# A change to a kernel

A Trainium2 kernel in raw Bass. Each change is traced through the code before it is run; then its result is given, and at the end why.

## The inputs

From the reference program:

~~~python
D_MODEL = 1024
BATCH = 1
SEQ = 256
DEPTH = 2
N_META = 16
CHUNK = 128
RET_HEADS = 8
RET_DK = D_MODEL // (2 * RET_HEADS)
RET_DV = 2 * RET_DK
SB_HEADS = 8
SB_DH = D_MODEL // (2 * SB_HEADS)
D_FF = ((8 * D_MODEL // 3 + 255) // 256) * 256
ROPE_BASE = 10000.0
EPS = 1e-6
COL_SIZES = [RET_HEADS * RET_DK, RET_HEADS * RET_DK, RET_HEADS * RET_DV, RET_HEADS * RET_DV,
             SB_HEADS * SB_DH, SB_HEADS * SB_DH, SB_HEADS * SB_DH, D_MODEL, D_MODEL]
D_IN = int(sum(COL_SIZES))
SPLITS = [int(s) for s in np.cumsum(COL_SIZES)[:-1]]
kernel_name = "hybrid_retention_stickbreaking_macaron"
_drawn_inputs = setup_inputs
def setup_inputs(seed: int = 0) -> dict:
    key = jax.random.key(seed)
    ks = jax.random.split(key, 20)
    f32 = jnp.float32
    def w(k, shape, fan_in):
        return jax.random.normal(k, shape, f32) * fan_in ** -0.5
    def gain(k, shape):
        return 1.0 + 0.01 * jax.random.normal(k, shape, f32)
    return {
        "x": jax.random.normal(ks[0], (BATCH, SEQ, D_MODEL), f32),
        "meta": jax.random.normal(ks[1], (N_META, D_MODEL), f32),
        "ffn1_norm": gain(ks[2], (DEPTH, D_MODEL)),
        "ffn1_w_gu": w(ks[3], (DEPTH, D_MODEL, 2 * D_FF), D_MODEL),
        "ffn1_w_down": w(ks[4], (DEPTH, D_FF, D_MODEL), D_FF),
        "mix_norm": gain(ks[5], (DEPTH, D_MODEL)),
        "w_in": w(ks[6], (DEPTH, D_MODEL, D_IN), D_MODEL),
        "ret_gn": gain(ks[7], (DEPTH, RET_HEADS * RET_DV)),
        "w_ret_proj": w(ks[8], (DEPTH, RET_HEADS * RET_DV, D_MODEL), RET_HEADS * RET_DV),
        "w_sb_proj": w(ks[9], (DEPTH, SB_HEADS * SB_DH, D_MODEL), SB_HEADS * SB_DH),
        "w_out": w(ks[10], (DEPTH, D_MODEL, D_MODEL), D_MODEL),
        "ffn2_norm": gain(ks[11], (DEPTH, D_MODEL)),
        "ffn2_w_gu": w(ks[12], (DEPTH, D_MODEL, 2 * D_FF), D_MODEL),
        "ffn2_w_down": w(ks[13], (DEPTH, D_FF, D_MODEL), D_FF),
        "final_norm": gain(ks[14], (D_MODEL,)),
    }
def setup_inputs(seed=0):
    import zlib
    import numpy as np
    out = dict(_drawn_inputs(seed))
    spreads = {}
    factors = {'ffn1_norm': 7.91, 'mix_norm': 5.114, 'ret_gn': 8.0, 'ffn2_norm': 8.0, 'final_norm': 5.756}
    for name, (base, spread) in spreads.items():
        noise = np.random.default_rng([zlib.crc32(name.encode()), seed]).standard_normal(out[name].shape)
        drawn = base * np.exp(spread * noise) if base else spread * noise
        out[name] = __import__('jax').numpy.asarray(drawn.astype(out[name].dtype))
    for name, factor in factors.items():
        out[name] = (out[name] * factor).astype(out[name].dtype)
    return out
~~~

## The kernel

This version passes the check below. Parts that the changes do not touch are left out, as marked.

~~~python
from contextlib import ExitStack
import concourse.bass as bass
import numpy as np
from concourse import mybir
F32 = mybir.dt.float32
F32R = mybir.dt.float32r
ALU = mybir.AluOpType
ACT = mybir.ActivationFunctionType
P = 128
D = 1024
DEPTH = 2
N_META = 16
SEQ = 256
T = N_META + SEQ
HEADS = 8
DK = 64
DV = 128
# ... lines 18 to 20 left out
FC = D_FF // P
# ... lines 22 to 25 left out
TOK = [(0, P), (P, P), (2 * P, T - 2 * P)]
TAIL, TAIL0 = T - 2 * P, 2 * P
TILES = TOK[:2]
SEG = [0, T]
# ... lines 30 to 33 left out
U_Q, U_K, U_V, U_G, U_SK, U_SV, U_GB, U_Y = 0, 2, 4, 8, 12, 14, 22, 26
U_SQ = [16, 17]
# ... lines 36 to 38 left out
Y_STEPS = [(j, kind, pr, half) for j, (kind, pr) in enumerate(Y_UNITS) for half in range(2 if kind == "r" else 1)]
Y_BANKS = [0, 2, 4]
S_Y = 2 * U_Y
# ... lines 42 to 45 left out
PER_LAYER = 2 * FFN + MIX
UNITS = U_Y - U_V + len(Y_UNITS)
PAIRS = DC // 2
# ... lines 49 to 54 stand in the diff
C_ONES, C_IDENT, C_NEG, C_CUM, C_ALL, C_NEG_TAIL, C_CUM_TAIL, C_LAST = (P * i for i in range(8))
SQUARES = 8 * P
def trunk(nc, stream, h_in, gains, gn_gains, tables, squares, h_out):
    with ExitStack() as ctx:
        def sb(name, shape, dt=F32):
            return ctx.enter_context(nc.sbuf_tensor(name, shape, dt))
        def sem(name):
            return ctx.enter_context(nc.semaphore(name))
# ... lines 63 to 65 left out
        h = sb("h", [P, DC, T])
        xh = sb("xh", [P, DC, T], F32R)
        xl = sb("xl", [P, DC, T], F32R)
# ... lines 69 to 82 stand in the diff
        sums_tail = sb("sums_tail", [P, P])
        ro_tail = sb("ro_tail", [P, P])
        so_tail = sb("so_tail", [P, P])
        sv = sb("sv", [P, 2, D // 2])
        rv_cols = sb("rv_cols", [P, HEADS, TAIL])
        sv_cols = sb("sv_cols", [P, HEADS // 2, 2, TAIL])
# ... lines 89 to 113 left out
        sp_hi, sp_lo = (g[:, FC - 2:FC, :].rearrange("p a t -> p (a t)")[:, 0:SCORES] for g in (gh, gl))
# ... lines 115 to 117 left out
        key_tail = ssq[:, :, :].rearrange("p a t -> p (a t)")[:, 0:4 * P]
        sa_tail, sp_tail = ms[:, 0:P], ms[:, P:2 * P]
        sp_tail_hi, sp_tail_lo = (g[:, MERGE_C + 1, 0:P] for g in (gh, gl))
        staged = rv_gb[:, 0:SQUARES - C_NEG]
        bank = ctx.enter_context(nc.psum_tensor("bank", [P, 8, 512], F32))
# ... lines 123 to 129 left out
        def twice(ap, q0):
            return ap[:, q0:T].unsqueeze(1).to_broadcast([P, 2, T - q0])
        def pair(n, q0):
            return bank[:, n:n + 2, q0:T]
        def first_query(l):
# ... lines 135 to 142 stand in the diff
            return 0 if U_K <= u < U_G or U_SK <= u < U_SV + 2 else qf
        def evicted(l, u):
            return l * UNITS + (u - U_V + 1)
# ... lines 146 to 149 left out
        raw_ready = [sem(f"raw_ready{i}") for i in range(RING)]
        hi_ready, lo_ready, piece_done = sem("hi_ready"), sem("lo_ready"), sem("piece_done")
        gains_in, gn_gains_in, table_in, squares_in = sem("gains_in"), sem("gn_gains_in"), sem("table_in"), sem("squares_in")
        h_loaded = [sem(f"h_loaded{p}") for p in range(PAIRS)]
        pads_ready, masks_ready, out_stored = sem("pads_ready"), sem("masks_ready"), sem("out_stored")
        scaled_out, out_ready, last_out = sem("scaled_out"), sem("out_ready"), sem("last_out")
        h_new, x_scaled, xh_ready, x_ready = sem("h_new"), sem("x_scaled"), sem("xh_ready"), sem("x_ready")
        sq_ready, ssq_added, ssum_done = sem("sq_ready"), sem("ssq_added"), sem("ssum_done")
        ms_ready, rms_ready, r_ready = sem("ms_ready"), sem("rms_ready"), sem("r_ready")
        gate_scaled, gate_act, up_gated = sem("gate_scaled"), sem("gate_act"), sem("up_gated")
        g_val, gh_ready, g_ready = sem("g_val"), sem("gh_ready"), sem("g_ready")
        unit_evicted, swapped, rot_cos, rot_sin, rotated = sem("unit_evicted"), sem("swapped"), sem("rot_cos"), sem("rot_sin"), sem("rotated")
        r_rotary, v_summed = sem("r_rotary"), sem("v_summed")
        v_turned, v_ready, rg_ready, sig_ready = sem("v_turned"), sem("v_ready"), sem("rg_ready"), sem("sig_ready")
        ret_scores, ret_decayed, ret_o, ro_ready = sem("ret_scores"), sem("ret_decayed"), sem("ret_o"), sem("ro_ready")
        rs_ready, rs_split, ret_var = sem("rs_ready"), sem("rs_split"), sem("ret_var")
        ln_ready, rr_ready, rn_ready, gated, rh_ready, ret_ready = (sem("ln_ready"), sem("rr_ready"), sem("rn_ready"),
                                                                  sem("gated"), sem("rh_ready"), sem("ret_ready"))
        z_done, sa_step, sp_made, sp_ready = sem("z_done"), sem("sa_step"), sem("sp_made"), sem("sp_ready")
        cum_done, pa_ready = sem("cum_done"), sem("pa_ready")
        sbo_done, sbh_ready, sb_ready = sem("sbo_done"), sem("sbh_ready"), sem("sb_ready")
        ret_tail_scores, ret_tail_decayed, ret_tail_o, ro_tail_ready = (sem("ret_tail_scores"), sem("ret_tail_decayed"),
                                                                        sem("ret_tail_o"), sem("ro_tail_ready"))
        z_tail_done, sa_tail_step, sp_tail_made, sp_tail_ready = (sem("z_tail_done"), sem("sa_tail_step"),
                                                                  sem("sp_tail_made"), sem("sp_tail_ready"))
        cum_tail_done, pa_tail_ready, sbo_tail_done, so_tail_ready = (sem("cum_tail_done"), sem("pa_tail_ready"),
# ... lines 176 to 183 stand in the diff
        def _(sp_):
            def load(j, n):
# ... lines 186 to 210 left out
                sp_.dma_start(h_out[:, 2 * p:2 * p + 2, :], h[:, 2 * p:2 * p + 2, N_META:T]).then_inc(out_stored, 16)
            sp_.wait_ge(out_stored, 16 * PAIRS)
# ... lines 213 to 219 stand in the diff
                pool.wait_ge(sq_ready, rnd * PAIRS + (p + 1))
                if p > 1:
                    pool.wait_ge(ssq_added, rnd * ADDS + (p - 1))
                pool.tensor_tensor(ssq[:, :, :], ssq[:, :, :], sqh[:, :, :], ALU.add).then_inc(ssq_added, 1)
            def layer(l):
                for i in range(3):
                    if i == 2:
                        place_queries(l)
                    for p in range(1, PAIRS):
# ... lines 229 to 246 stand in the diff
            pool.wait_ge(r_ready, 3 * DEPTH + 1)
            pool.wait_ge(scaled_out, DC)
            pool.tensor_tensor(h[:, DC - 2:DC, N_META:T], h[:, DC - 2:DC, N_META:T], twice(r, N_META),
                               ALU.mult).then_inc(last_out, 1)
        @block.scalar
        def _(eng):
            def raw_count(n, slot):
                return (n - slot) * (16 // RING) + 16
            def split_hi(n, slot, first=False):
# ... lines 256 to 258 left out
                eng.activation(w_hi[:, slot, :], raw[:, slot, :], ACT.Copy).then_inc(hi_ready, 1)
            def hi_of_h(rnd, p, q0):
                c = 2 * p
                eng.wait_ge(x_scaled, rnd * DC + (c + 2))
                eng.activation(xh[:, c:c + 2, q0:T], xg[:, p % 2, :, q0:T], ACT.Copy).then_inc(xh_ready, 1)
# ... lines 264 to 279 left out
            def ffn(l, f):
# ... lines 281 to 283 left out
                last = first_query(l) > 0 and f == 1
                q0 = first_query(l) if f else 0
                rms(l * 3 + 2 * f, q0)
                eng.preload_act_table_set("silu_and_others")
                with eng.Fori(0, ITERS) as it:
# ... lines 289 to 294 left out
                    eng.activation(gh[:, bass.ds(it * 2, 2), q0:T], gv[:, :, q0:T], ACT.Copy).then_inc(gh_ready, 1)
# ... lines 296 to 301 left out
                        if not last or s + RING < FFN:
                            split_hi(base + (s + RING), (off + s) % RING)
# ... lines 304 to 309 stand in the diff
                    split_hi(base + (s + RING), (FFN + s) % RING)
                    u = s // 2
                    if s == 1:
                        rms(l * 3 + 1, 0)
                    if s == 2 * U_V:
                        eng.preload_act_table_set("silu_and_others")
                    if s % 2 and u < U_V:
                        q0 = first_kept(u, qf)
                        if u > 1:
                            eng.wait_ge(rotated, l * U_V + u - 1)
                        for q in range(4):
                            a, b = 32 * q, 32 * (q ^ 1)
                            eng.activation(crossed[u % 2][b:b + 32, :, q0:T], bank[a:a + 32, 2 * (u % 2):2 * (u % 2) + 2, q0:T],
                                           ACT.Copy).then_inc(swapped, 1)
                    k = s // 2 - 1 - U_SV
                    if s % 2 == 0 and 0 <= k < 2:
                        eng.wait_ge(v_turned, l * 6 + (4 + k + 1))
                        eng.activation(sv[:, 0:2, 256 * k:256 * k + 256],
                                       bank[:, 6, :].rearrange("p (i f) -> p i f", i=2), ACT.Copy).then_inc(v_ready, 1)
                        if k:
                            eng.activation(sv_tail[:, :], bank[:, 7, 3 * P:4 * P], ACT.Copy).then_inc(sv_tail_ready, 1)
                    if s % 2 and U_G <= u < U_SK:
# ... lines 332 to 377 left out
                    if (s - SB0) % 2 == 1 and 0 <= hd < HEADS:
                        eng.wait_ge(sbo_joined, l * HEADS + (hd + 1))
                        f0 = DK * (hd % 2)
                        eng.activation(gh[f0:f0 + DK, SB_C + hd // 2, qf:T], bank[f0:f0 + DK, 7, qf:T],
                                       ACT.Copy).then_inc(sbh_ready, 1)
# ... lines 383 to 387 left out
                    if 0 <= k < PAIRS:
                        for gate, unit in ((ga, U_GA[k]), (gb, U_GB + k)):
                            eng.wait_ge(unit_evicted, evicted(l, unit))
                            eng.activation(gate[:, 2 * k:2 * k + 2, qf:T], gate[:, 2 * k:2 * k + 2, qf:T],
                                           ACT.Sigmoid).then_inc(sig_ready, 1)
                    if S_Y <= s < S_OUT and Y_STEPS[s - S_Y][1] == "s":
                        k = Y_STEPS[s - S_Y][2]
                        eng.wait_ge(y_merged, l * PAIRS + (k + 1))
                        c = MERGE_C + 2 * k
# ... lines 397 to 402 stand in the diff
                ffn(l, 1)
            eng.dma_start(h[:, 0:2, :], h_in[:, 0:2, :]).then_inc(h_loaded[0], 16)
# ... lines 405 to 407 left out
            for j, pairs in enumerate([[0], [1], [2, 3], []]):
# ... lines 409 to 413 left out
            eng.wait_ge(pads_ready, 1)
# ... lines 415 to 417 left out
        def _(eng):
            def split_lo(n, slot):
                eng.wait_ge(hi_ready, n + 1)
                eng.tensor_tensor(w_lo[:, slot, :], raw[:, slot, :], w_hi[:, slot, :].bitcast(F32),
                                  ALU.subtract).then_inc(lo_ready, 1)
# ... lines 423 to 486 left out
            def mixer(l):
                base = l * PER_LAYER + FFN
                qf = first_query(l)
                eng.wait_ge(table_in, 16)
                eng.wait_ge(gn_gains_in, 16)
                for s in range(MIX):
                    u = s // 2
                    if s == 1:
                        norm_factor(l * 3 + 1, 0)
                        eng.wait_ge(r_ready, l * 3 + 2)
                        eng.tensor_tensor(r_cos, cos, r[:, :], ALU.mult).then_inc(r_rotary, 1)
                        eng.tensor_tensor(r_sin, sin, r[:, :], ALU.mult).then_inc(r_rotary, 1)
                        eng.wait_ge(r_rotary, 2 * l + 2)
                    if s % 2 == 0 and 0 < u <= U_V:
                        k = u - 1
                        q0 = first_kept(k, qf)
                        tk, uk = crossed[k % 2], upright[k % 2]
# ... lines 504 to 517 stand in the diff
                        if hd:
                            eng.wait_ge(ret_ready, l * HEADS + hd)
                        eng.tensor_tensor(rn[:, qf:T], ro[:, qf:T], rr[:, qf:T], ALU.mult).then_inc(rn_ready, 1)
                        eng.wait_ge(rn_ready, l * HEADS + (hd + 1))
                        eng.wait_ge(rg_ready, l * PAIRS + (hd // 2 + 1))
                        eng.scalar_tensor_tensor(rn[:, qf:T], rn[:, qf:T], gn_gain[:, bass.ds(l, 1), hd], rg[:, hd, qf:T],
                                                 ALU.mult, ALU.mult).then_inc(gated, 1)
                    hd = (s - RET0 - 4) // 2
                    if (s - RET0) % 2 == 0 and 0 <= hd < HEADS:
                        eng.wait_ge(rh_ready, l * HEADS + (hd + 1))
                        eng.tensor_tensor(gl[:, RET_C + hd, qf:T], rn[:, qf:T], gh[:, RET_C + hd, qf:T].bitcast(F32),
                                          ALU.subtract).then_inc(ret_ready, 1)
                    hd = (s - RET0 - 2) // 2
                    if (s - RET0) % 2 == 0 and 0 <= hd < HEADS:
                        eng.wait_ge(rs_ready, l * 2 * HEADS + 2 * (hd + 1))
                        eng.tensor_tensor(rs_lo[:, qf:T], rs[:, qf:T], rs_hi[:, qf:T].bitcast(F32), ALU.subtract).then_inc(rs_split, 1)
                    if s == SB_TAIL + 1:
                        eng.wait_ge(sa_tail_step, 3 * l + 3)
                        for whole_or_hi in (sp_tail, sp_tail_hi):
                            eng.scalar_tensor_tensor(whole_or_hi, bank[:, 7, 0:P], 0.0, sa_tail, ALU.max, ALU.add).then_inc(sp_tail_made, 1)
                        eng.wait_ge(sp_tail_made, 2 * l + 2)
                        eng.tensor_tensor(sp_tail_lo, sp_tail, sp_tail_hi.bitcast(F32), ALU.subtract).then_inc(sp_tail_ready, 1)
# ... lines 540 to 555 left out
                    if (s - SB0) % 2 == 0 and 0 <= hd < HEADS:
                        eng.wait_ge(sbh_ready, l * HEADS + (hd + 1))
                        c, f0 = SB_C + hd // 2, DK * (hd % 2)
# ... lines 559 to 575 left out
                    if s % 2 and u < U_Y:
                        q0 = first_kept(u, qf)
                        res, rb = pair(2 * (u % 2), q0), twice(r, q0)
# ... lines 579 to 583 left out
                        elif u < U_SK or U_SV <= u < U_SV + 2:
                            if u == U_V:
                                eng.wait_ge(rot_sin, l * U_V + U_V)
                            if U_V < u <= U_G:
                                eng.wait_ge(v_turned, l * 6 + (u - U_V))
                            if U_G < u < U_SK:
# ... lines 590 to 594 left out
                            if u >= U_G and u < U_SK:
                                eng.tensor_tensor(scl[:, :, q0:T], res, rb, ALU.mult).then_inc(unit_evicted, 1)
                            else:
                                b = 2 * (u % 2)
                                if u < U_G:
                                    hd = 2 * (u - U_V)
                                    eng.tensor_tensor(rv_cols[:, hd:hd + 2, :], pair(b, TAIL0), twice(r, TAIL0), ALU.mult)
                                else:
                                    if u == U_SV:
                                        eng.wait_ge(pads_ready, 4)
                                    c = 2 * (u - U_SV)
                                    for i, f0 in enumerate((0, DK)):
                                        eng.tensor_tensor(sv_cols[f0:f0 + DK, c:c + 2, i, :], bank[f0:f0 + DK, b:b + 2, TAIL0:T],
                                                          r[f0:f0 + DK, TAIL0:T].unsqueeze(1).to_broadcast([DK, 2, TAIL]), ALU.mult)
# ... lines 609 to 630 stand in the diff
                            c = 2 * k
                            eng.tensor_tensor(dst[:, c:c + 2, q0:T], res, rb, ALU.mult).then_inc(unit_evicted, 1)
                    if S_Y <= s < S_OUT and Y_STEPS[s - S_Y][1] == "s":
                        j, _, k, _ = Y_STEPS[s - S_Y]
                        c = 2 * k
                        eng.wait_ge(sig_ready, l * 2 * PAIRS + (2 * k + 2))
                        eng.tensor_tensor(gb[:, c:c + 2, qf:T], pair(Y_BANKS[j % 3], qf), gb[:, c:c + 2, qf:T],
                                          ALU.mult).then_inc(unit_evicted, 1)
                        eng.wait_ge(unit_evicted, evicted(l, U_Y + j))
                        eng.tensor_tensor(ga[:, c:c + 2, qf:T], ga[:, c:c + 2, qf:T], gb[:, c:c + 2, qf:T],
                                          ALU.add).then_inc(y_merged, 1)
# ... lines 642 to 647 left out
                    if (s - RET0) % 2 == 1 and 0 <= hd < HEADS:
# ... lines 649 to 651 left out
                        eng.tensor_tensor(bank[:, 5, TAIL0:T], bank[:, 5, TAIL0:T], ro_tail[:, TAIL * hd:TAIL * hd + TAIL],
                                          ALU.add).then_inc(ret_o_joined, 1)
                    hd = (s - SB0 - 3) // 2
                    if (s - SB0) % 2 == 1 and 0 <= hd < HEADS:
# ... lines 656 to 658 left out
                        f0 = DK * (hd % 2)
                        eng.tensor_tensor(bank[f0:f0 + DK, 7, TAIL0:T], bank[f0:f0 + DK, 7, TAIL0:T],
# ... lines 661 to 666 stand in the diff
                        eng.wait_ge(v_turned, l * 6 + (k + 1))
                        if k:
                            eng.wait_ge(v_ready, l * 6 + k)
                        eng.tensor_reduce(vsum[:, 0:2, :], turned, mybir.AxisListType.X, ALU.add).then_inc(v_summed, 1)
                        if k == 3:
                            eng.tensor_reduce(vsum[:, 2, 0:1], bank[:, 5, 3 * P:4 * P], mybir.AxisListType.X, ALU.add).then_inc(v_summed, 1)
                        eng.wait_ge(v_summed, l * 5 + (k + 1))
                        eng.scalar_tensor_tensor(rv[:, 0:2, 256 * k:256 * k + 256].rearrange("p i (m f) -> p i m f", m=2),
                                                 vsum[:, 0:2, :].unsqueeze(3).to_broadcast([P, 2, 2, P]), -1.0 / DV, turned,
                                                 ALU.mult, ALU.add).then_inc(v_ready, 1)
                        if k == 3:
                            eng.wait_ge(v_summed, l * 5 + 5)
                            eng.scalar_tensor_tensor(rv_tail[:, :], vsum[:, 2, 0:1].to_broadcast([P, P]), -1.0 / DV,
                                                     bank[:, 5, 3 * P:4 * P], ALU.mult, ALU.add).then_inc(rv_tail_ready, 1)
                    hd = (s - RET0) // 2
                    if (s - RET0) % 2 == 0 and 0 <= hd < HEADS:
# ... lines 683 to 685 left out
                        eng.wait_ge(ret_scores, l * HEADS + (hd + 1))
                        eng.tensor_tensor(dec[:, qf:T], bank[:, 4, qf:T], table[:, c + qf:c + T], ALU.mult).then_inc(ret_decayed, 1)
                        eng.tensor_tensor(dec[:, T:SCORES], bank[:, 4, T:SCORES], table[:, c:c + T - P], ALU.mult).then_inc(ret_decayed, 1)
# ... lines 689 to 719 left out
        def _(pe):
            def use(n, slot, blocks, before=None):
                pe.wait_ge(lo_ready, n + 1)
                for b, (hi, lo, out, first, last) in enumerate(blocks):
# ... lines 724 to 729 left out
                    mm = pe.matmul(out, wl, hi, start=False, stop=last)
# ... lines 731 to 734 left out
            def sum_of_squares(rnd, q0, final=False):
# ... lines 736 to 738 left out
                mm = pe.matmul(bank[:, 4, q0:T], ones, ssq[:, 1, q0:T], start=False, stop=not final)
                if final:
                    pe.wait_ge(sq_ready, rnd * PAIRS + PAIRS)
                    pe.matmul(bank[:, 4, q0:T], ones, sqh[:, 0, q0:T], start=False, stop=False)
                    mm = pe.matmul(bank[:, 4, q0:T], ones, sqh[:, 1, q0:T], start=False, stop=True)
# ... lines 744 to 750 left out
            def ffn(l, f):
# ... lines 752 to 770 left out
                for q in range(QUADS):
                    for c in range(ITERS):
# ... lines 773 to 780 left out
                        use(base + s, (off + s) % RING,
                            [(gh[:, k, q0:T], gl[:, k, q0:T], bank[:, 4 * q + m, q0:T], first, last)
                             for k, m, first, last in blocks],
                            {4: lambda: pe.wait_ge(up_gated, fi * ITERS + ITERS)} if q == c == 0 else None)
            def turn_values(b, cols):
                for m in range(2):
                    for j, (t0, _) in enumerate(TILES):
                        mm = pe.transpose(bank[:, b, 256 * j + P * m:256 * j + P * m + P], scl[:, m, t0:t0 + P], ident)
                if cols is not None:
                    mm = pe.transpose(bank[:, b + 1, 3 * P:4 * P], cols, ident)
                mm.then_inc(v_turned, 1)
            def mixer(l):
                base = l * PER_LAYER + FFN
                rnd = l * 3 + 1
                qf = first_query(l)
                def piece(s, blocks, before=None):
                    use(base + s, (FFN + s) % RING, blocks, before)
                def subtract_sums(hd):
                    pe.wait_ge(sp_ready, l * HEADS + (hd + 1))
                    for part in (sp_hi, sp_lo):
# ... lines 801 to 810 stand in the diff
                    u = s // 2
                    before = {}
# ... lines 813 to 817 left out
                    if s < S_Y:
                        if s % 2 == 0 and 2 <= u < U_V + 2:
                            pe.wait_ge(rot_cos, l * U_V + (u - 1))
                        elif s % 2 == 0 and u >= 2:
                            pe.wait_ge(unit_evicted, evicted(l, u - 2))
                        q0 = first_kept(u, qf)
                        piece(s, k_half(xh, xl, s % 2, 2 * (u % 2), q0), before)
                    elif s < S_OUT:
# ... lines 826 to 828 left out
                        if half == 0 and j != 2:
                            pe.wait_ge(unit_evicted, evicted(l, U_Y + j - (2 if j < 2 else 3)))
                        if (kind, k) == ("s", 0):
                            pe.wait_ge(sb_ready, l * HEADS + HEADS)
                        if kind == "r":
                            piece(s, k_half(gh, gl, half, Y_BANKS[j % 3], qf, c0=RET_C), before)
                        else:
                            piece(s, k_half(gh, gl, 0, Y_BANKS[j % 3], qf, halves=1, c0=SB_C), before)
                    else:
                        p, half = (s - S_OUT) // 2, s % 2
                        if half == 0 and p:
                            pe.wait_ge(unit_evicted, evicted(l, U_Y + OUT_AFTER[p]))
                        blocks = k_half(gh, gl, half, OUT_BANKS[p], qf, c0=MERGE_C)
# ... lines 842 to 846 left out
                    for u0, cnt, first, b, cols in ((U_V, 4, 0, 4, rv_cols[:, :, :].rearrange("p h t -> p (h t)")),
                                                    (U_SV, 2, 4, 6, sv_cols[:, :, :, :].rearrange("p c i t -> p (c i t)"))):
                        k = s // 2 - 1 - u0
                        if s % 2 == 0 and 0 <= k < cnt:
                            if s == 2 * U_V + 2:
                                pe.wait_ge(squares_in, 32)
                            pe.wait_ge(unit_evicted, evicted(l, u0 + k))
                            if k:
# ... lines 855 to 864 stand in the diff
                        pe.matmul(bank[:, 5, P:2 * P], rv_tail[:, :], weight_tail[:, :], start=True, stop=True).then_inc(ret_tail_o, 1)
                    hd = (s - RET0 - 1) // 2
                    if (s - RET0) % 2 == 1 and 0 <= hd < HEADS:
# ... lines 868 to 872 left out
                        for i, (t0, _) in enumerate(TILES):
                            q = max(t0, qf)
                            c = SEG[i] + q - t0
                            mm = pe.matmul(bank[:, 5, q:T], rv[:, i, hd * DV:(hd + 1) * DV],
                                           dec[:, c:c + T - q], start=(i == 0), stop=(i == 1))
                        mm.then_inc(ret_o, 1)
# ... lines 879 to 882 left out
                        pe.matmul(bank[:, 5, qf:T], ones_r, rs_lo[:, qf:T], start=False, stop=True).then_inc(ret_var, 1)
                    hd = (s - RET0) // 2
# ... lines 885 to 896 stand in the diff
                        if hd:
                            pe.wait_ge(sb_ready, l * HEADS + hd)
                        else:
                            pe.wait_ge(so_tail_ready, l + 1)
                        for i, (t0, _) in enumerate(TILES):
                            q = max(t0, qf)
                            c = SEG[i] + q - t0
                            mm = pe.matmul(bank[:, 7, q:T], sv[:, i, hd // 2 * P:(hd // 2 + 1) * P],
                                           pa[:, c:c + T - q], start=(i == 0), stop=(i == 1))
                        mm.then_inc(sbo_done, 1)
                    hd = (s - SB0) // 2
# ... lines 908 to 928 stand in the diff
                        pe.wait_ge(sp_tail_ready, l + 1)
                        for part in (sp_tail_hi, sp_tail_lo):
                            pe.matmul(bank[:, 7, 0:P], cum_tail_r, part, start=False, stop=True, skip_group_check=True)
                            mm = pe.matmul(bank[:, 7, P:2 * P], last_r, part, start=False, stop=True, skip_group_check=True)
                        mm.then_inc(cum_tail_done, 1)
# ... lines 934 to 944 left out
def piece_stream(a):
    pieces = []
    def k_halves(w, c0, cols, halves=2):
        for half in range(halves):
            part = w[half * 4 * P:(half + 1) * 4 * P, c0:c0 + cols]
            pieces.append(part.reshape(4, P, cols).transpose(1, 0, 2).reshape(P, PIECE))
    def ffn(gu, down):
        for it in range(ITERS):
            k_halves(gu, it * 2 * P, 2 * P)
            k_halves(gu, D_FF + it * 2 * P, 2 * P)
        for q in range(QUADS):
            for c in range(ITERS - 2):
                part = down[c * 2 * P:(c + 1) * 2 * P, q * 4 * P:(q + 1) * 4 * P]
                pieces.append(part.reshape(2, P, 4, P).transpose(1, 2, 0, 3).reshape(P, PIECE))
            for half in range(2):
                part = down[(FC - 4) * P:, (q * 4 + half * 2) * P:(q * 4 + half * 2 + 2) * P]
# ... lines 961 to 981 left out
    for hd in range(HEADS):
# ... lines 983 to 1015 left out
~~~

## The check

Each version is built for the chip and then run in the instruction-level simulator with its race detector on. The run must end, and the outputs must be finite and agree with the reference within bounds. A version can fail by a data race, a semaphore race, a deadlock, NaN or inf, wrong values, a read of memory that it has not written, or a refusal by the build. The simulator fills memory that was never written with NaN and refuses most reads of bytes that still belong to an earlier tile. The race detector takes semaphore waits and drains, with what follows from them, as order. Queue order serves between TensorE's matmuls and transposes, except in the row-tile case below; on another engine it does not order a compute instruction's write after an earlier compute instruction's read, whatever the distance. It also counts as data races, when nothing orders them, two engines on one PSUM bank and 32-partition quadrant, reads included; two matmuls from different row tiles of one tiling mode into one bank and quadrant; and two Pool instructions in which different Q7 cores both read or both write the same 16 partitions, the cores being counted from each operand's start partition. A wait on an engine's compute instruction covers its earlier compute instructions. Most reads of SBUF or PSUM bytes last written under another tensor's name are refused, padding included.

## Change 1, to the kernel above

~~~diff
--- before.py
+++ after.py
@@ -49,6 +49,8 @@
 ADDS = PAIRS - 1
 RET0, SB0 = 24, 37
 RET_TAIL, SB_TAIL = 20, 36
+Q_HI = [11, 34, 40]
+K_HI = [12, 27]
 NEG = -2.0 ** 100
 C_COS, C_SIN, C_DECAY = 0, T, 2 * T
 C_TAIL = C_DECAY + HEADS * T
@@ -69,14 +71,14 @@
         gh = sb("gh", [P, FC, T], F32R)
         gl = sb("gl", [P, FC, T], F32R)
         RET_C, SB_C, MERGE_C = 0, 8, 12
-        qz = sb("qz", [P, 4, 2, T])
+        qs = sb("qs", [P, 4, 2, T], F32R)
         rk = sb("rk", [P, 4 * T])
         rv_gb = sb("rv_gb", [P, DC * T])
         rv = rv_gb[:, 0:2 * D].rearrange("p (i f) -> p i f", i=2)
         rg = sb("rg", [P, DC, T])
         sk = sb("sk", [P, 4 * T])
-        sq1 = sb("sq1", [P, 2, T])
-        sqz_tail = sb("sqz_tail", [P, 2, 2, TAIL])
+        rqz_tail = sb("rqz_tail", [P, 4, 2, TAIL])
+        sqz_tail = sb("sqz_tail", [P, 4, 2, TAIL])
         rv_tail = sb("rv_tail", [P, P])
         sv_tail = sb("sv_tail", [P, P])
         weight_tail = sb("weight_tail", [P, P])
@@ -135,8 +137,15 @@
             return N_META if isinstance(l, int) and l == DEPTH - 1 else 0
         def pair_of(keys, c):
             return keys[:, c * T:(c + 2) * T].rearrange("p (c t) -> p c t", t=T)
-        def key_tile(keys, hd, t0):
-            return keys[:, hd // 2 * T + t0:hd // 2 * T + t0 + P]
+        def all_pairs(x):
+            return x[:, :].rearrange("p (c t) -> p c t", t=T)
+        def stack_chunk(branch, hd):
+            return RET_C + hd if branch == 0 else SB_C + hd if hd < 4 else MERGE_C + hd - 2
+        def stacks(g, branch, unit, rows, parity):
+            c0 = stack_chunk(branch, 4 * unit)
+            return g[rows:rows + DK, c0:c0 + 4, 0:TAIL0].rearrange("p (c i) t -> p c i t", i=2)[:, :, parity, :]
+        def keys_of(keys, unit, rows):
+            return pair_of(keys, 2 * unit)[rows:rows + DK, :, 0:TAIL0]
         def tail_keys(keys):
             return keys[:, :].rearrange("p (c t) -> p c t", t=T)[:, :, TAIL0:T].unsqueeze(2).to_broadcast([P, 4, HEADS, TAIL])
         def first_kept(u, qf):
@@ -176,8 +185,9 @@
                                                                       sem("sbo_tail_done"), sem("so_tail_ready"))
         key_tail_ready = sem("key_tail_ready")
         rv_tail_ready, sv_tail_ready, sums_tail_ready = sem("rv_tail_ready"), sem("sv_tail_ready"), sem("sums_tail_ready")
-        ret_o_joined, sbo_joined, sa_joined, sq1_placed = (sem("ret_o_joined"), sem("sbo_joined"), sem("sa_joined"),
-                                                           sem("sq1_placed"))
+        ret_o_joined, sbo_joined, sa_joined = sem("ret_o_joined"), sem("sbo_joined"), sem("sa_joined")
+        q_hi, q_ready, k_hi, k_lo, k_stacked = sem("q_hi"), sem("q_ready"), sem("k_hi"), sem("k_lo"), sem("k_stacked")
+        rq_tail_in, sq_tail_in = sem("rq_tail_in"), sem("sq_tail_in")
         y_merged, yh_ready, y_ready = sem("y_merged"), sem("yh_ready"), sem("y_ready")
         block = ctx.enter_context(nc.Block())
         @block.sync
@@ -213,7 +223,7 @@
         @block.gpsimd
         def _(pool):
             pool.memset(eps[:, :], EPS).then_inc(pads_ready, 1)
-            pool.memset(qz[:, :, :, :], 0.0).then_inc(pads_ready, 1)
+            pool.memset(rqz_tail[:, :, :, :], 0.0).then_inc(pads_ready, 1)
             pool.memset(sqz_tail[:, :, :, :], 0.0).then_inc(pads_ready, 1)
             pool.memset(sv_cols[:, :, :, :], 0.0).then_inc(pads_ready, 1)
             def add_squares(rnd, p):
@@ -229,18 +239,33 @@
                         add_squares(l * 3 + i, p)
             def place_keys(keys):
                 pool.tensor_copy(key_tail.rearrange("p (c h t) -> p c h t", c=4, h=HEADS), tail_keys(keys)).then_inc(key_tail_ready, 1)
+            def place_tail_queries(dst, queries, placed):
+                pool.wait_ge(pads_ready, 3)
+                for i, f0 in enumerate((0, DK)):
+                    mm = pool.tensor_copy(dst[f0:f0 + DK, :, i, :], all_pairs(queries)[f0:f0 + DK, :, TAIL0:T])
+                mm.then_inc(placed, 1)
+            def keys_lo(l, branch, keys):
+                for unit in range(2):
+                    pool.wait_ge(k_hi, l * 8 + 4 * branch + 2 * (unit + 1))
+                    for i, f0 in enumerate((0, DK)):
+                        pool.tensor_tensor(stacks(gl, branch, unit, f0, i), keys_of(keys, unit, f0),
+                                           stacks(gh, branch, unit, f0, i).bitcast(F32), ALU.subtract).then_inc(k_lo, 1)
             def place_queries(l):
-                qf = first_query(l)
                 pool.wait_ge(ssum_done, l * 3 + 2)
                 pool.wait_ge(rotated, l * U_V + U_V)
                 place_keys(rk)
+                pool.wait_ge(key_tail_ready, 2 * l + 1)
+                place_tail_queries(rqz_tail, sk, rq_tail_in)
+                keys_lo(l, 0, rk)
+                pool.wait_ge(k_lo, l * 8 + 4)
                 pool.wait_ge(ret_tail_scores, l + 1)
                 pool.wait_ge(unit_evicted, evicted(l, U_SK + 1))
                 place_keys(sk)
+                pool.wait_ge(key_tail_ready, 2 * l + 2)
+                keys_lo(l, 1, sk)
                 pool.wait_ge(unit_evicted, evicted(l, U_SQ[1]))
-                pool.wait_ge(ret_scores, l * HEADS + HEADS)
-                for i, f0 in enumerate((0, DK)):
-                    pool.tensor_copy(qz[f0:f0 + DK, 2:4, i, qf:T], sq1[f0:f0 + DK, :, qf:T]).then_inc(sq1_placed, 1)
+                place_tail_queries(sqz_tail, rk, sq_tail_in)
+                pool.wait_ge(sq_tail_in, l + 1)
             layers(pool, layer)
             for p in range(1, PAIRS - 1):
                 add_squares(3 * DEPTH, p)
@@ -304,6 +329,10 @@
             def mixer(l):
                 base = l * PER_LAYER + FFN
                 qf = first_query(l)
+                def queries_hi(queries, c, n):
+                    for i, f0 in enumerate((0, DK)):
+                        eng.activation(qs[f0:f0 + DK, c:c + n, i, qf:T], all_pairs(queries)[f0:f0 + DK, c:c + n, qf:T],
+                                       ACT.Copy).then_inc(q_hi, 1)
                 for s in range(MIX):
                     if s >= S_OUT and s % 2:
                         take_h(l * 3 + 2, (s - S_OUT) // 2, qf)
@@ -397,6 +426,31 @@
                         eng.activation(gh[:, c:c + 2, qf:T], ga[:, 2 * k:2 * k + 2, qf:T], ACT.Copy).then_inc(yh_ready, 1)
                     if s == S_OUT - 1:
                         eng.preload_act_table_set("sqrt_and_others")
+                    if s == Q_HI[0]:
+                        eng.wait_ge(rotated, l * U_V + U_K)
+                        queries_hi(sk, 0, 4)
+                    for unit in range(2):
+                        for branch, keys in ((0, rk), (1, sk)):
+                            if s == K_HI[branch] + 2 * unit:
+                                if branch == 0:
+                                    eng.wait_ge(rotated, l * U_V + U_K + unit + 1)
+                                else:
+                                    eng.wait_ge(unit_evicted, evicted(l, U_SK + unit))
+                                for i, f0 in enumerate((0, DK)):
+                                    eng.activation(stacks(gh, branch, unit, f0, i), keys_of(keys, unit, f0), ACT.Copy).then_inc(k_hi, 1)
+                            if s == K_HI[branch] + 2 * unit + 1:
+                                for i, f0 in enumerate((0, DK)):
+                                    eng.activation(stacks(gl, branch, unit, DK - f0, i), keys_of(keys, unit, f0),
+                                                   ACT.Copy).then_inc(k_stacked, 1)
+                            if s == K_HI[branch] + 4 + unit:
+                                eng.wait_ge(k_lo, l * 8 + 4 * branch + 2 * (unit + 1))
+                                for i, f0 in enumerate((0, DK)):
+                                    eng.activation(stacks(gh, branch, unit, DK - f0, i), stacks(gl, branch, unit, f0, i).bitcast(F32),
+                                                   ACT.Copy).then_inc(k_stacked, 1)
+                        if s == Q_HI[1 + unit]:
+                            eng.wait_ge(unit_evicted, evicted(l, U_SQ[unit]))
+                            eng.wait_ge(ret_scores, l * HEADS + 4 * (unit + 1))
+                            queries_hi(rk, 2 * unit, 2)
             def layer(l):
                 ffn(l, 0)
                 mixer(l)
@@ -504,14 +558,8 @@
                         eng.tensor_tensor(tk[:, :, q0:T], tk[:, :, q0:T], twice(r_sin, q0), ALU.mult).then_inc(rot_sin, 1)
                         eng.wait_ge(rot_sin, l * U_V + (k + 1))
                         eng.wait_ge(rot_cos, l * U_V + (k + 1))
-                        if k < U_K:
-                            eng.wait_ge(pads_ready, 2)
-                            c = 2 * k
-                            eng.tensor_tensor(qz[0:DK, c:c + 2, 0, q0:T], uk[0:DK, :, q0:T], tk[0:DK, :, q0:T], ALU.add)
-                            eng.tensor_tensor(qz[DK:P, c:c + 2, 1, q0:T], uk[DK:P, :, q0:T], tk[DK:P, :, q0:T],
-                                              ALU.add).then_inc(rotated, 1)
-                        else:
-                            eng.tensor_tensor(pair_of(rk, 2 * (k - U_K)), uk, tk, ALU.add).then_inc(rotated, 1)
+                        dst = pair_of(sk if k < U_K else rk, 2 * (k % U_K))
+                        eng.tensor_tensor(dst[:, :, q0:T], uk[:, :, q0:T], tk[:, :, q0:T], ALU.add).then_inc(rotated, 1)
                     hd = (s - RET0 - 3) // 2
                     if (s - RET0) % 2 == 1 and 0 <= hd < HEADS:
                         eng.wait_ge(rr_ready, l * HEADS + (hd + 1))
@@ -609,22 +657,14 @@
                                 eng.tensor_tensor(scl[:, :, 0:TAIL0], bank[:, b:b + 2, 0:TAIL0],
                                                   r[:, 0:TAIL0].unsqueeze(1).to_broadcast([P, 2, TAIL0]), ALU.mult).then_inc(unit_evicted, 1)
                         elif u in U_SQ:
-                            def scaled_queries(dst, rows, cols):
-                                n = cols.stop - cols.start
-                                return eng.scalar_tensor_tensor(dst, bank[rows, 2 * (u % 2):2 * (u % 2) + 2, cols], DK ** -0.5,
-                                                                r[rows, cols].unsqueeze(1).to_broadcast([rows.stop - rows.start, 2, n]),
-                                                                ALU.mult, ALU.mult)
                             if u == U_SQ[0]:
-                                eng.wait_ge(ret_scores, l * HEADS + 4)
-                                for i, f0 in enumerate((0, DK)):
-                                    mm = scaled_queries(qz[f0:f0 + DK, 0:2, i, q0:T], slice(f0, f0 + DK), slice(q0, T))
-                            else:
-                                eng.wait_ge(pads_ready, 4)
-                                for i, f0 in enumerate((0, DK)):
-                                    scaled_queries(sqz_tail[f0:f0 + DK, :, i, :], slice(f0, f0 + DK), slice(TAIL0, T))
-                                mm = scaled_queries(sq1[:, :, q0:T], slice(0, P), slice(q0, T))
-                            mm.then_inc(unit_evicted, 1)
+                                eng.wait_ge(k_stacked, l * 16 + 8)
+                                eng.wait_ge(key_tail_ready, 2 * l + 1)
+                            eng.scalar_tensor_tensor(pair_of(rk, 2 * U_SQ.index(u))[:, :, q0:T], res, DK ** -0.5, rb,
+                                                     ALU.mult, ALU.mult).then_inc(unit_evicted, 1)
                         elif u < U_SV:
+                            if u == U_SK:
+                                eng.wait_ge(rq_tail_in, l + 1)
                             eng.tensor_tensor(pair_of(sk, 2 * (u - U_SK)), res, rb, ALU.mult).then_inc(unit_evicted, 1)
                         else:
                             dst, k = (ga, U_GA.index(u)) if u < U_GB else (gb, u - U_GB)
@@ -661,6 +701,12 @@
                                           so_tail[f0:f0 + DK, TAIL * hd:TAIL * hd + TAIL], ALU.add).then_inc(sbo_joined, 1)
                     for n in [] if s == MIX - 2 else [s - 1, s] if s == MIX - 1 else [s]:
                         split_lo(base + (n + RING), (FFN + n) % RING)
+                    for part, queries, c, n in ((0, sk, 0, 4), (1, rk, 0, 2), (2, rk, 2, 2)):
+                        if s == Q_HI[part] + 1:
+                            eng.wait_ge(q_hi, l * 6 + 2 * (part + 1))
+                            for i, f0 in enumerate((0, DK)):
+                                eng.tensor_tensor(qs[DK - f0:2 * DK - f0, c:c + n, i, qf:T], all_pairs(queries)[f0:f0 + DK, c:c + n, qf:T],
+                                                  qs[f0:f0 + DK, c:c + n, i, qf:T].bitcast(F32), ALU.subtract).then_inc(q_ready, 1)
                     k = s // 2 - 1 - U_V
                     if s % 2 == 0 and 0 <= k < 4:
                         turned = bank[:, 4, :].rearrange("p (i m f) -> p i m f", i=2, m=2)
@@ -801,10 +847,19 @@
                         pe.matmul(bank[:, 6, qf:SCORES], cum_r, part[:, qf:], start=False, stop=True, skip_group_check=True)
                         mm = pe.matmul(bank[:, 6, P:T], allneg_r, part[:, T:SCORES], start=False, stop=True, skip_group_check=True)
                     mm.then_inc(cum_done, 1)
+                def scores(b, branch, hd):
+                    chunk = stack_chunk(branch, hd)
+                    for i, (t0, _) in enumerate(TILES):
+                        q = max(t0, qf)
+                        c = SEG[i] + q - t0
+                        for g in (gh, gl):
+                            mm = pe.matmul(bank[:, b, c:c + T - q], g[:, chunk, t0:t0 + P], qs[:, hd // 2, hd % 2, q:T],
+                                           start=(i == 0 and g is gh), stop=True, skip_group_check=True)
+                    return mm
                 def tail_scores(b, queries):
                     for c in range(4):
                         mm = pe.matmul(bank[:, b, 2 * TAIL * c:2 * TAIL * (c + 1)].rearrange("p (i q) -> p i q", i=2),
-                                       key_tail[:, P * c:P * (c + 1)], queries(c), start=(c == 0), stop=True, skip_group_check=True)
+                                       key_tail[:, P * c:P * (c + 1)], queries[:, c, :, :], start=(c == 0), stop=True, skip_group_check=True)
                     return mm
                 first_unit(rnd, lambda half, before: piece(half, k_half(xh, xl, half, 0, qf), before), 0, 0)
                 for s in range(2, MIX):
@@ -855,10 +910,10 @@
                                 pe.wait_ge(v_ready, l * 6 + first + k)
                             turn_values(b, cols if k == cnt - 1 else None)
                     if s == RET_TAIL:
-                        pe.wait_ge(pads_ready, 4)
+                        pe.wait_ge(rq_tail_in, l + 1)
                         pe.wait_ge(key_tail_ready, 2 * l + 1)
                         pe.wait_ge(v_ready, l * 6 + 4)
-                        tail_scores(5, lambda c: qz[:, c, :, TAIL0:T]).then_inc(ret_tail_scores, 1)
+                        tail_scores(5, rqz_tail).then_inc(ret_tail_scores, 1)
                     if s == RET_TAIL + 2:
                         pe.wait_ge(ret_tail_decayed, l + 1)
                         pe.wait_ge(rv_tail_ready, l + 1)
@@ -885,12 +940,9 @@
                     if (s - RET0) % 2 == 0 and 0 <= hd < HEADS:
                         if hd == 0:
                             pe.wait_ge(masks_ready, 2)
-                        for i, (t0, _) in enumerate(TILES):
-                            q = max(t0, qf)
-                            c = SEG[i] + q - t0
-                            mm = pe.matmul(bank[:, 4, c:c + T - q], key_tile(rk, hd, t0),
-                                           qz[:, hd // 2, hd % 2, q:T], start=(i == 0), stop=True, skip_group_check=True)
-                        mm.then_inc(ret_scores, 1)
+                            pe.wait_ge(k_stacked, l * 16 + 8)
+                            pe.wait_ge(q_ready, l * 6 + 2)
+                        scores(4, 0, hd).then_inc(ret_scores, 1)
                     hd = (s - SB0 - 3) // 2
                     if (s - SB0) % 2 == 1 and 0 <= hd < HEADS:
                         pe.wait_ge(pa_ready, l * HEADS + (hd + 1))
@@ -908,21 +960,19 @@
                     if (s - SB0) % 2 == 0 and 0 <= hd < HEADS:
                         if hd:
                             pe.wait_ge(pa_ready, l * HEADS + hd)
-                        if hd == 4:
-                            pe.wait_ge(sq1_placed, 2 * l + 2)
-                        for i, (t0, _) in enumerate(TILES):
-                            q = max(t0, qf)
-                            c = SEG[i] + q - t0
-                            pe.matmul(bank[:, 6, c:c + T - q], key_tile(sk, hd, t0),
-                                      qz[:, hd // 2, hd % 2, q:T], start=(i == 0), stop=True, skip_group_check=True)
+                        if hd == 0:
+                            pe.wait_ge(k_stacked, l * 16 + 16)
+                        if hd % 4 == 0:
+                            pe.wait_ge(q_ready, l * 6 + 4 + hd // 2)
+                        scores(6, 1, hd)
                         pe.matmul(strided_pair(0, T, P), ident_r[:, :],
                                   neg_r[:, :].unsqueeze(1).to_broadcast([P, 2, P]),
                                   start=False, stop=True, skip_group_check=True).then_inc(z_done, 1)
                     if s == SB_TAIL:
-                        pe.wait_ge(unit_evicted, evicted(l, U_SQ[1]))
+                        pe.wait_ge(sq_tail_in, l + 1)
                         pe.wait_ge(key_tail_ready, 2 * l + 2)
                         pe.wait_ge(v_ready, l * 6 + 6)
-                        tail_scores(7, lambda c: qz[:, c, :, TAIL0:T] if c < 2 else sqz_tail[:, c - 2, :, :])
+                        tail_scores(7, sqz_tail)
                         pe.matmul(bank[:, 7, 0:P], ident_r[:, :], neg_tail_r, start=False, stop=True,
                                   skip_group_check=True).then_inc(z_tail_done, 1)
                     if s == SB_TAIL + 1:
~~~

### Trace

1. Hunks in order.
- Constants `Q_HI = [11, 34, 40]` and `K_HI = [12, 27]`: step numbers.
- `qz` (F32) becomes `qs` (F32R), same size. `sq1` goes, `rqz_tail` is new, `sqz_tail` has four pairs.
- Helpers `all_pairs`, `stack_chunk`, `stacks`, `keys_of`.
- Semaphores `q_hi`, `q_ready`, `k_hi`, `k_lo`, `k_stacked`, `rq_tail_in`, `sq_tail_in`; `sq1_placed` goes.
- Pool: memset of `rqz_tail`, tail queries, `keys_lo`.
- ScalarE: `queries_hi`, the key high parts and the crossed halves.
- VectorE: rotated queries into `sk`, stick-breaking queries into `rk`, low parts into `qs`.
- TensorE: `scores` with F32R stacks on banks 4 and 6; both tails read padded tiles.

2. Arithmetic. For an even head, `qs` rows 0-63 hold q_hi and rows 64-127 hold q_lo; `gh` has k_hi over k_lo, and `gl` has k_lo over k_hi. The two matmuls give hi·hi + lo·lo, then lo·hi + hi·lo, the whole product. An odd head mirrors the rows: for f0=64, `qs[DK - f0:2 * DK - f0, ...]` is rows 0-63. Every row read is written, columns `qf:T`.

3. Do the PSUM flags suit four matmuls? With qf=0, i=0 writes columns 0-271 and i=1 writes 272-415. Only `i == 0 and g is gh` has start. It clears the bits of the whole bank; the `gl` matmul then adds. At i=1 the first matmul finds clear bits and overwrites, and the second adds. That matches the PSUM accumulation rule of the Trainium skill.

4. Do stack chunks collide? D_FF=2816 gives FC=22. Retention uses 0-7; stick-breaking heads 0-3 use 8-11 and heads 4-7 use 14-17. `sp_hi` takes 20-21 and `sp_tail_hi` takes 13, so those are clear. Output of head hd lands in chunk 8+hd//2: heads 0 and 1 in 8, heads 2 and 3 in 9, heads 6 and 7 in 11. Each such chunk's scores precede that output on TensorE, whose result feeds the writer through `sbo_done` and `sbo_joined`. Retention output hd lands in chunk hd after its own scores. Merged values reach 14-17 only after `y_merged`, behind later matmuls. Aliases in the left-out buffer lines cannot be checked.

5. `sk` as query holder. VectorE writes pairs 0 and 2 at s=2 and 4. ScalarE waits `rotated` for l*4+2 and reads at s=11; VectorE reads at s=12 after `q_hi` l*6+2. At s=25 VectorE overwrites `sk`. Queue order does not protect a write after VectorE's own read. At s=24, however, TensorE waits `q_ready` l*6+2 before `ret_scores`, and VectorE waits `ret_scores` l*8+1 in its own s=24 step. That orders VectorE's and ScalarE's reads. The Pool read is covered by `eng.wait_ge(rq_tail_in, l + 1)`.

6. `rk` changes from keys to queries at s=33. Its readers are the two ScalarE copies, Pool's subtract and `place_keys`. `k_stacked` reaches l*16+8 after s=13, 15, 16 and 17, two each; the last four follow waits on `k_lo` l*8+2 and l*8+4. `key_tail_ready` 2l+1 covers the key copy. At s=35 unit 17 writes pair 2, while the low-part read is pair 0. In the next layer, `rk` and `sk` are rewritten after `z_done` and the tail results, which descend from `q_ready`, `k_stacked` 16, `sq_tail_in` and `key_tail_ready` 2l+2.

7. `qs` reuse. Part 1 at s=34 waits `unit_evicted` of unit 16 and `ret_scores` l*8+4, so heads 0-3 are finished (head 3 at s=30). Part 2 at s=40 waits l*8+8 (head 7 at s=38). VectorE follows at s=35 and 41 with `q_hi` l*6+4 and +6. TensorE waits +4 at s=37 and +6 at hd=4, s=45. Counts agree: two increments per part.

8. Can the Pool queue deadlock? It needs `rotated` l*4+4 (VectorE s=8), then `k_hi` l*8+2 and +4 (ScalarE s=12, 14), which ScalarE issues before its `k_lo` waits at s=16 and 17. Next come `ret_tail_scores` (s=20) and `evicted(l, U_SK + 1)` (s=27). `k_hi` +6 and +8 come at s=27 and 29, ahead of ScalarE's waits at s=31 and 32. The last waits on unit 17 (s=35), and TensorE asks for `sq_tail_in` at s=36. VectorE's s=25 wait needs only early Pool work. Every printed edge points back.

9. Pool cores. An operand starting at partition 64 puts core 0 on 64-79, where a full operand has core 4. Each change of form has a wait: `ssum_done` and `key_tail_ready` 2l+1 before the first half copies, `k_lo` l*8+4 before `place_keys(sk)`, `key_tail_ready` 2l+2 before the second `keys_lo`, `sq_tail_in` before `add_squares`. `pads_ready` 3 covers both padded memsets; the `sv_cols` memset is covered by later `add_squares` behind `ssum_done`. The half operations share start partitions, so their cores agree.

10. Removed waits. TensorE's `pads_ready` 4 at the retention tail served `qz`; `rq_tail_in` now follows the padding wait, and `sv_cols` keeps VectorE's own wait. `ret_scores` in Pool guarded `qz`; ScalarE now holds that guard for `qs`. The `sq1_placed` wait is replaced by `q_ready`.

11. Legality and space. VectorE's two SBUF inputs both start at f0, so the quadrants match. Outputs start at 0 or 64. Pool touches only SBUF. Shapes are [64, 2, 256] for stacks and keys, [64, 4, 16] for tails. `sq1` frees 2176 bytes; the tail tiles add 768. The F32R operands of `scores` are written through F32R views, as `gh` and `gl` are elsewhere. The Trainium skill does not say whether Pool may write float32r; only the builder can tell, and no printed line speaks against it.

12. Weighing. No fault is established. The riskiest access is the s=25 write of `sk` after VectorE's own read; `pe.wait_ge(q_ready, l * 6 + 2)` followed by VectorE's `ret_scores` wait closes it. Residual doubt lies in left-out aliases of `sk`, `gh` and `gl`. The forecast is a pass.

Verdict before the run: it passes the check (chance of passing: 80 in 100).

### Result

The version passed the check. It also gave the right result on a Trainium2 chip.

## Why change 1 passed

A near version failed with a data race:

~~~text
RaceCondition: Serialization hazard (Pool instruction with Q7 core 4 reading SBUF partitions 64-79 then Pool instruction with Q7 core 0 reading SBUF partitions 64-79): the earlier instruction is Pool instruction #16 and engine Pool is only synchronized with Pool instructions through #15 when the current instruction issues; two Q7 cores both reading, or both writing, the same 16 SBUF partitions at the same time can corrupt data and hang the Pool engine (seen on trn2 hardware). Make the Pool engine wait for the earlier instruction's completion before it issues the current one.
Earlier instruction:
[cut]
~~~

From that version to this one:

~~~diff
--- before.py
+++ after.py
@@ -255,12 +255,16 @@
                 pool.wait_ge(rotated, l * U_V + U_V)
                 place_keys(rk)
+                pool.wait_ge(key_tail_ready, 2 * l + 1)
                 place_tail_queries(rqz_tail, sk, rq_tail_in)
                 keys_lo(l, 0, rk)
+                pool.wait_ge(k_lo, l * 8 + 4)
                 pool.wait_ge(ret_tail_scores, l + 1)
                 pool.wait_ge(unit_evicted, evicted(l, U_SK + 1))
                 place_keys(sk)
+                pool.wait_ge(key_tail_ready, 2 * l + 2)
                 keys_lo(l, 1, sk)
                 pool.wait_ge(unit_evicted, evicted(l, U_SQ[1]))
                 place_tail_queries(sqz_tail, rk, sq_tail_in)
+                pool.wait_ge(sq_tail_in, l + 1)
             layers(pool, layer)
             for p in range(1, PAIRS - 1):
~~~

The Pool queue could most easily have broken it. `place_keys` reads all 128 partitions, so core 4 reads 64-79. The new half copies and subtractions start at `f0` = 0 and then 64, and from start 64 core 0 reads 64-79. The message gives the rule: two Q7 cores both reading, or both writing, the same 16 partitions must not overlap. The Trainium skill adds that consecutive Pool instructions are no barrier between cores.

The near version's message names core 4 and then core 0, with Pool synchronized only through #15 when the later instruction issues. The pair is likely `place_keys(rk)` and the `f0` = 64 copy in `place_tail_queries(rqz_tail, sk, rq_tail_in)`. That copy's own wait is `pads_ready` 3, which the memsets meet.

Here `pool.wait_ge(key_tail_ready, 2 * l + 1)` stands between them. The other added waits sit at the remaining changes of form. `k_lo` l*8+4 precedes the full `place_keys(sk)`, and `key_tail_ready` 2l+2 precedes the second `keys_lo`. `sq_tail_in` l+1 precedes the next `add_squares`. Removing one of these three alone: not run.

Half operations can follow each other, since starts 0 and 64 both use cores 0-3, on separate partitions.

The trace in hindsight. Step 9 decided it: it counted core 0 against core 4 on partitions 64-79 and matched a wait to each change between full and half operands. The near version's message confirms the hazard. Step 12 ranked the `sk` write at s=25 as riskiest, and its order holds through `q_ready` l*6+2 and `ret_scores` l*8+1.

Recounted: `k_stacked` reaches 8 after s=13, 15, 16 and 17; the score columns are 0-271 and 272-415; 2176 bytes are freed and 768 added.

Steps 4 and 12 left aliases in lines left out, and step 11 left Pool writing float32r. The pass settles these for the build and simulator. The right result reported from a Trainium2 chip is separate evidence.

To carry over. When Pool work is split into operands starting at partition 64 beside full 128-partition Pool operands, recount the cores from each start and look for a completion wait in the Pool queue at every switch between the two forms.
